# A change to a kernel

A Trainium2 kernel in raw Bass. Each change is traced through the code before it is run; then its result is given, and at the end why.

## The inputs

From the reference program:

~~~python
D_MODEL = 1024
BATCH = 1
SEQ = 512
DEPTH = 1
DEC_BATCH = 8
DEC_SEQ = 8
PAST_LEN = 4096
PAGE_SIZE = 128
H_M = 4
DH_M = D_MODEL // (2 * H_M)
W_M = H_M * DH_M
H_F = 8
DH_F = D_MODEL // (2 * H_F)
W_F = H_F * DH_F
D_MIX = W_M + W_F
N_IN = 4 * W_M + 2 * H_M + 3 * W_F + H_F
D_FF = -(-8 * D_MODEL // (3 * 256)) * 256
CHUNK = 128
Q_BLOCK = 128
FOX_F_BIAS = 4.0
EPS = 1e-6
kernel_name = 'hymba_mlstm_fox_decode_step'
_drawn_inputs = setup_inputs
def setup_inputs(seed: int = 0) -> dict:
    key = jax.random.key(seed)
    ks = jax.random.split(key, 24)
    n_pages = PAST_LEN // PAGE_SIZE
    n_pool = (DEC_BATCH * n_pages * 5) // 4
    nrm = lambda kk, shape, s=1.0: s * jax.random.normal(kk, shape, jnp.float32)
    return {
        'x_prompt': nrm(ks[0], (BATCH, SEQ, D_MODEL)),
        'x_sample': nrm(ks[1], (DEC_BATCH, DEC_SEQ, D_MODEL)),
        'cache_fox_k': nrm(ks[2], (DEPTH, n_pool, PAGE_SIZE, H_F, DH_F)),
        'cache_fox_v': nrm(ks[3], (DEPTH, n_pool, PAGE_SIZE, H_F, DH_F)),
        'cache_fox_logf': jax.nn.log_sigmoid(nrm(ks[4], (DEPTH, n_pool, PAGE_SIZE, H_F)) + FOX_F_BIAS),
        'page_table': jax.random.permutation(ks[5], n_pool)[: DEC_BATCH * n_pages].reshape(DEC_BATCH, n_pages).astype(jnp.int32),
        'state_mlstm_C': nrm(ks[6], (DEPTH, DEC_BATCH, H_M, DH_M, DH_M), 0.5),
        'state_mlstm_n': nrm(ks[7], (DEPTH, DEC_BATCH, H_M, DH_M), 0.5),
        'state_mlstm_m': nrm(ks[8], (DEPTH, DEC_BATCH, H_M)),
        'norm_mix_g': 1.0 + nrm(ks[9], (DEPTH, D_MODEL), 0.01),
        'w_in': nrm(ks[10], (DEPTH, D_MODEL, N_IN), D_MODEL ** -0.5),
        'b_m_igate': nrm(ks[11], (DEPTH, H_M), 0.1),
        'b_m_fgate': jnp.linspace(3.0, 6.0, H_M)[None, :] + nrm(ks[12], (DEPTH, H_M), 0.1),
        'b_f_fgate': FOX_F_BIAS + nrm(ks[13], (DEPTH, H_F), 0.1),
        'mlstm_head_g': 1.0 + nrm(ks[14], (DEPTH, W_M), 0.01),
        'w_out': nrm(ks[15], (DEPTH, D_MIX, D_MODEL), D_MIX ** -0.5),
        'norm_ffn_g': 1.0 + nrm(ks[16], (DEPTH, D_MODEL), 0.01),
        'w_gate': nrm(ks[17], (DEPTH, D_MODEL, D_FF), D_MODEL ** -0.5),
        'w_up': nrm(ks[18], (DEPTH, D_MODEL, D_FF), D_MODEL ** -0.5),
        'w_down': nrm(ks[19], (DEPTH, D_FF, D_MODEL), D_FF ** -0.5),
        'norm_final_g': 1.0 + nrm(ks[20], (D_MODEL,), 0.01),
    }
def setup_inputs(seed=0):
    import zlib
    import numpy as np
    out = dict(_drawn_inputs(seed))
    spreads = {}
    factors = {'cache_fox_logf': 3.644,
     'norm_mix_g': 2.931,
     'mlstm_head_g': 8.0,
     'norm_ffn_g': 8.0,
     'norm_final_g': 5.872}
    for name, (base, spread) in spreads.items():
        noise = np.random.default_rng([zlib.crc32(name.encode()), seed]).standard_normal(out[name].shape)
        drawn = base * np.exp(spread * noise) if base else spread * noise
        out[name] = jnp.asarray(drawn.astype(out[name].dtype))
    for name, factor in factors.items():
        out[name] = (out[name] * factor).astype(out[name].dtype)
    return out
~~~

## The kernel

This version passes the check below. Parts that the changes do not touch are left out, as marked.

~~~python
from contextlib import ExitStack
import numpy as np
import concourse.bass as bass
from concourse import mybir
F32 = mybir.dt.float32
F32R = mybir.dt.float32r
I32 = mybir.dt.int32
ALU = mybir.AluOpType
ACT = mybir.ActivationFunctionType
AX = mybir.AxisListType
P = 128
D = 1024
KT = D // P
SEQ, DB, DS = 512, 8, 8
NS = DB * DS
T = SEQ + NS
TH = T // 2
ST = SEQ // P
HM, DM = 4, 128
HF, DF = 8, 64
NJ = HF // 2
# ... lines 22 to 27 left out
PAST = PAGES * PAGE
EPS = 1e-6
NEG = -1e30
ROWS_F, ROWS_FF = 32, 64
GR = ROWS_FF + HF
QM, KM, VM, OM, QF, KF, VF = 0, 4, 8, 12, 16, 20, 24
NT_IN = 28
# ... lines 35 to 47 left out
def constants():
    s, t = np.arange(P)[:, None], np.arange(P)[None, :]
    causal_t = np.where(s <= t, 0.0, NEG)
    causal_n = np.where(t <= s, 0.0, NEG)
    s6, t6 = np.arange(NS)[:, None], np.arange(NS)[None, :]
    causal_s = np.full((P, NS), NEG)
    causal_s[:NS] = np.where((s6 <= t6) & (s6 // DS == t6 // DS), 0.0, NEG)
    block = np.zeros((P, DB))
    block[:NS] = s6 // DS == np.arange(DB)[None, :]
    new_mask = np.full((P, DB, NS), NEG)
    for b in range(DB):
        for q in range(DS):
            for h in range(HF):
# ... lines 61 to 68 stand in the diff
    sel8[np.arange(HF), np.arange(HF)] = 1.0
    selq = np.repeat(np.eye(HF), DS, axis=1)
    reset = np.ones(T)
    reset[0] = 0.0
    reset[SEQ::DS] = 0.0
    rows = np.zeros((HF, HM * P + HF * P + NS + 2 * T))
    rows[:HM, :HM * P] = sel4.reshape(HM, -1)
    rows[:, HM * P:HM * P + HF * P] = sel8.reshape(HF, -1)
    rows[:, HM * P + HF * P:HM * P + HF * P + NS] = selq
# ... lines 78 to 84 stand in the diff
    with ctx:
        def sb(name, shape, dt=F32):
            return ctx.enter_context(nc.sbuf_tensor(name, shape, dt))
        def sem(name):
            return ctx.enter_context(nc.semaphore(name))
        PS = ctx.enter_context(nc.psum_tensor("PS", [P, 8, 512], F32))
        wide = sb("wide", [P, WIDE_COLS])
        rowc = sb("rowc", [HF, ROW_COLS])
        gains = sb("gains", [P, 3 * KT + HM])
        epsc = sb("epsc", [P, 1])
        o = 0
        ident = wide[:, o:o + P]; o += P
        causal_t = wide[:, o:o + P]; o += P
        causal_n = wide[:, o:o + P]; o += P
        causal_s = wide[:, o:o + NS]; o += NS
        block_of = wide[:, o:o + DB]; o += DB
# ... lines 101 to 107 stand in the diff
        selq = rowc[:, o:o + NS]; o += NS
        keep = rowc[:, o:o + T]; o += T
        drop = rowc[:, o:o + T]
        qbd = sb("qbd", [P, 2, NJ, NS])
        kf_new = sb("kf_new", [P, NJ, NS])
        qf_new = sb("qf_new", [P, NJ, NS])
        vf_new = sb("vf_new", [NS, HF * DF])
        bias_new = sb("bias_new", [NS, DB, NS])
        ptab = sb("ptab", [1, DB * PAGES], I32)
        pidx = sb("pidx", [P, 2], I32)
        pgs = sb("pgs", [P, 2, HF])
        gbias = sb("gbias", [GR, 1])
        wg = sb("wg", [P, KT, GR])
        m_top = sb("m_top", [HM, T])
        emt = sb("emt", [HM, T])
        winter = sb("winter", [HM, NS])
        ca = sb("ca", [ROWS_F + HM, T])
        cat = sb("cat", [P, ST + 1, ROWS_F + HM])
        lff = sb("lff", [HF, T])
        ncf = sb("ncf", [HF, T])
        mst = sb("mst", [HM, DB])
        dec = sb("dec", [HM, DB])
        nml = sb("nml", [HM, 1])
        mout = sb("mout", [HM, 1 + DB])
        decb = sb("decb", [P, HM, DB])
        nst = sb("nst", [P, HM, DB])
        nnew = sb("nnew", [P, HM, DB])
        ctp = sb("ctp", [P, HM, DM + 1])
        smx = sb("smx", [NS, CH])
        snm = sb("snm", [NS, 2])
        ssum = sb("ssum", [NS, CH])
        sri = sb("sri", [P, 2])
        osb = sb("osb", [P, HF * DF])
        fmx = sb("fmx", [P, 5, ST])
        base = -(-nc.sbuf_base // 32) * 32
        arena = sb("arena", [P, ARENA])
        assert nc.sbuf_base == base + 4 * ARENA
        at = [0]
        def take(words):
            at[0] += words
            assert at[0] <= ARENA, at[0]
            return arena[:, at[0] - words:at[0]]
# ... lines 150 to 160 left out
        mixT = xT
# ... lines 162 to 166 left out
        PT = take(NT_IN * T).rearrange("p (n t) -> p n t", n=NT_IN)
        at[0] = X_AT
        lg = take(2 * HF * PAGE).rearrange("p (a h k) -> p a h k", a=2, h=HF)
        gu, gd = (take(T)[0:GR] for _ in range(2))
        at[0] = ROWS_AT
        gx, ge = (take(T)[0:GR] for _ in range(2))
        li, lfm, bm, mt, mprev, a0 = (take(T)[0:HM] for _ in range(6))
        at[0] = ACT_AT
        sq = take(2 * T).rearrange("p (a t) -> p a t", a=2)
        rb = take(T)
        at[0] = H_AT
        knat, vnat, fnat = (take((ST + 1) * 512).rearrange("p (i c) -> p i c", i=ST + 1) for _ in range(3))
        at[0] = W_AT
        ctm = take(HM * DB * DM).rearrange("p (h b v) -> p h b v", h=HM, b=DB)
# ... lines 181 to 196 stand in the diff
        ncm = take(512).rearrange("p (i s) -> p i s", i=ST)
        pts = take(2 * 512).rearrange("p (i s) -> p i s", i=2)
        at[0] = H_AT
        scp = take(ST * 512).rearrange("p (i s) -> p i s", i=ST)
        pp = take(ST * 512).rearrange("p (i s) -> p i s", i=ST)
        assert at[0] <= H_AT + 2 * (ST + 1) * 512
        at[0] = H_AT
        kring = [take(PC * NJ * P).rearrange("p (g j k) -> p g j k", g=PC, j=NJ) for _ in range(4)]
# ... lines 205 to 215 left out
        bias = [take(PAST) for _ in range(2)]
        at[0] = W_AT
        w_raw = [take(WSLOT) for _ in range(2)]
# ... lines 219 to 223 left out
        stage = take(2 * T).rearrange("p (a t) -> p a t", a=2)
        bscr = nc.dram_tensor("bias_scratch", [DB, HF, PAST], F32, kind="Internal").ap()
        names = """const_in x_in0 x_in1 x_in2 x_in3 x_again small_in state_in idx_in lg_in w_in0 w_in1
            k_in0 k_in1 k_in2 k_in3 k_first0 k_first1 k_first2 k_first3
            v_last0 v_last1 v_last2 v_last3 v_in0 v_in1 v_in2 v_in3 bias_in0 bias_in1 bias_out out_dma zeroed
            sq_ready sq_used root_done rinv_done h_ready
# ... lines 230 to 237 stand in the diff
            y_ready y_out passed""".split()
        S = {n: sem(n) for n in names}
        x_in = [S[f"x_in{i}"] for i in range(4)]
        w_in = [S["w_in0"], S["w_in1"]]
        k_in = [S[f"k_in{i}"] for i in range(4)]
        v_in = [S[f"v_in{i}"] for i in range(4)]
# ... lines 244 to 246 left out
        def pair(b):
            return PS[:, b:b + 2, 0:TH]
        def halves(ap):
            return ap.rearrange("p (a t) -> p a t", a=2)
# ... lines 251 to 267 left out
        def _(sp):
            for i in range(4):
                sp.dma_start(xT[:, 2 * i:2 * i + 2, :], A["x"][:, 2 * i:2 * i + 2, :]).then_inc(x_in[i], 16)
            sp.dma_start(wide[:, :], A["wide"]).then_inc(S["const_in"], 16)
            sp.dma_start(rowc[:, :], A["rows"]).then_inc(S["const_in"], 16)
            sp.dma_start(gains[:, :], A["gains"]).then_inc(S["const_in"], 16)
            sp.dma_start(wg[:, :, :], A["wgate"]).then_inc(S["small_in"], 16)
            sp.dma_start(gbias[:, :], A["gbias"]).then_inc(S["small_in"], 16)
            sp.dma_start(ptab[:, :], A["ptab"]).then_inc(S["small_in"], 16)
            sp.dma_start(mst[:, :], A["m"]).then_inc(S["small_in"], 16)
            sp.dma_start(nst[:, :, :], A["n"]).then_inc(S["small_in"], 16)
# ... lines 279 to 294 left out
            sp.dma_start(ctm[:, :, :, :], A["C"]).then_inc(S["state_in"], 16)
# ... lines 296 to 301 left out
            def load_bias(b, par, wait):
                if wait:
                    sp.wait_ge(S["sc_evac"], (b - 1) * CH)
                for h in range(HF):
                    src = bass.AP(bscr.tensor, b * (HF * PAST) + h * PAST, [[0, DS], [1, PAST]])
                    sp.dma_start(bias[par][h * DS:(h + 1) * DS, :], src).then_inc(bias_in[par], 16)
            sp.wait_ge(S["small_in"], 5 * 16)
            sp.wait_ge(S["bias_out"], 8 * 16)
# ... lines 310 to 312 left out
            sp.wait_ge(S["out_dma"], 16 * OUT_EARLY)
# ... lines 314 to 333 left out
            def x_again():
                sp.wait_ge(S["mixed"], KT)
                sp.dma_start(xT[:, :, :], A["x"]).then_inc(S["x_again"], 16)
# ... lines 337 to 342 left out
            for kt in range(KT):
                sp.wait_ge(S["y_ready"], kt + 1)
                sp.dma_start(A["o_y"][:, kt, :], y[:, kt, :]).then_inc(S["y_out"], 16)
            sp.wait_ge(S["y_out"], KT * 16)
        @blk.gpsimd
        def _(pool):
            nc.gpsimd.memset(epsc[:, :], EPS).then_inc(S["zeroed"], 1)
            nc.gpsimd.memset(ca[:, :], 0.0).then_inc(S["zeroed"], 1)
            nc.gpsimd.memset(qbd[:, :, :, :], 0.0).then_inc(S["zeroed"], 1)
            pool.dma_start(pidx[:, :], A["pidx"]).then_inc(S["idx_in"], 16)
# ... lines 353 to 365 left out
            for half in range(2):
                nc.gpsimd.indirect_dma_start(
                    lg[:, half, :, :].rearrange("p h k -> p (h k)"), None, A["logf"],
                    bass.IndirectOffsetOnAxis(ap=pidx[:, half:half + 1], axis=0)).then_inc(S["lg_in"], 16)
            split_lows(NT_IN, w_raw_in, w_hi_in, w_lo_in, WT, 0, first=1)
            pool.wait_ge(S["page_done"], 1)
            for b in range(DB):
                pool.dma_start(bscr[b].rearrange("h (g k) -> g h k", g=PAGES),
                               lg[(b % 4) * PAGES:(b % 4 + 1) * PAGES, b // 4, :, :]).then_inc(S["bias_out"], 16)
            pool.wait_ge(S["rows_ready"], 1)
            pool.dma_start(A["o_logf"], lff[:, :]).then_inc(S["out_dma"], 16)
            pool.dma_start(A["o_m"], mout[:, :]).then_inc(S["out_dma"], 16)
            pool.wait_ge(S["tile_evac"], NT_IN)
            pool.dma_start(A["o_kf"], PT[:, KF:KF + NJ, :]).then_inc(S["out_dma"], 16)
            pool.dma_start(A["o_vf"], PT[:, VF:VF + NJ, :]).then_inc(S["out_dma"], 16)
            pool.wait_ge(S["ct_out"], HM)
            pool.dma_start(A["o_C"], ctm[:, :, :, :]).then_inc(S["out_dma"], 16)
            pool.dma_start(A["o_n"], nnew[:, :, :]).then_inc(S["out_dma"], 16)
            pool.dma_start(A["o_Cp"], ctp[:, :, :]).then_inc(S["out_dma"], 16)
            pool.wait_ge(S["new_copied"], 2)
            pool.wait_ge(S["zeroed"], 3)
            def queries(b, par):
                if not (isinstance(b, int) and b < 2):
                    pool.wait_ge(S["sc_done"], (b - 1) * CH)
                for p2 in range(2):
                    rows = slice(p2 * DF, p2 * DF + DF)
                    dst = stepped(qbd[rows, par, :, :], p2 * DS, [[NS + 2 * DS, NJ], [1, DS]])
                    nc.gpsimd.tensor_copy(dst, qf_new[rows, :, bass.ds(b * DS, DS)]).then_inc(S["q_ready"], 1)
# ... lines 394 to 398 left out
            pool.wait_ge(S["out_dma"], 16 * OUT_EARLY)
# ... lines 400 to 426 left out
        def _(act):
# ... lines 428 to 434 left out
            def split_high(u, s, raw, hi, words, first=False):
# ... lines 436 to 439 left out
                a.copy(hi[s][:, 0:words], raw[s][:, 0:words]).then_inc(S["wh_ready"], 1)
            def normalised(n):
                for kt in range(KT):
                    act.wait_ge(S["nh_ready"], n * KT + kt + 1)
                    a.copy(h_hi[:, kt, :], sq[:, kt % 2, :]).then_inc(S["nhi_ready"], 1)
# ... lines 445 to 451 left out
            def projected(i, ahead):
                for t in range(4):
# ... lines 454 to 458 left out
                    a.copy(dst, pair(2 * t)).then_inc(S["tile_evac"], 1)
# ... lines 460 to 465 left out
            a.activation(winter[:, :], mprev[:, SEQ:T], ACT.Exp)
            a.activation(dec[:, :], dec[:, :], ACT.Exp)
            a.activation(ca[0:HM, 0:SEQ], a0[:, 0:SEQ], ACT.Exp, bias=nml[:, 0:1])
            a.activation(ca[0:HM, SEQ:T], a0[:, SEQ:T], ACT.Exp).then_inc(S["rows_act"], 1)
            act.wait_ge(S["rows_act"], 1)
            for n in range(1, 3 * (ST + 1), 2):
                rows = P if n % (ST + 1) < ST else NS
                dst = (knat, vnat, fnat)[n // (ST + 1)]
                act.wait_ge(S["nat_done"], n + 1)
                a.copy(dst[0:rows, n % (ST + 1), :], PS[0:rows, n % 4, :]).then_inc(S["nat_out_s"], 1)
            a.activation(PT[:, OM:OM + HM, :], PT[:, OM:OM + HM, :], ACT.Sigmoid).then_inc(S["sig_ready"], 1)
            act.wait_ge(S["cat_evac"], 2)
# ... lines 478 to 491 stand in the diff
                    act.wait_ge(S["mg_ready"], n + 1)
                    if n >= 2:
                        act.wait_ge(S["mst_ready"], n - 1)
                    ab = cat[0:rows, i, ROWS_F + h:ROWS_F + h + 1]
                    e = a.activation(me[0:rows, n % 2, 0:w], gm[0:rows, n % 2, 0:w], ACT.Exp, bias=ab)
# ... lines 497 to 511 stand in the diff
                    act.wait_ge(S["f_max"], ST * h)
                a.copy(ncb, PS[:, 0, :]).then_inc(S["fb_evac"], 1)
            for h in range(HF):
                if h == 0:
                    fox_biases(0)
                for i in range(ST):
# ... lines 518 to 521 left out
                    a.activation(pp[:, i, 0:w], scp[:, i, 0:w], ACT.Exp, bias=fmx[:, 2, i:i + 1],
# ... lines 523 to 525 left out
                for j in range(ST):
# ... lines 527 to 530 left out
                    a.copy(pts[:, j % 2, j * P:SEQ], PS[:, 5 + j % 2, j * P:SEQ]).then_inc(S["ft_evac"], 1)
                act.wait_ge(S["fo_done"], (h + 1) * ST)
                rows = slice((h % 2) * DF, (h % 2) * DF + DF)
                a.copy(mixT[rows, NJ + h // 2, 0:SEQ], PS[0:DF, 7, :]).then_inc(S["fo_evac"], 1)
            act.wait_ge(S["fo_done"], HF * ST)
            act.wait_ge(S["out_dma"], 16 * OUT_EARLY)
            act.wait_ge(S["new_copied"], 3)
            a.copy(vn_hi[0:NS, :], vf_new[:, :]).then_inc(S["vh_ready"], 1)
            def sample(b):
                first = isinstance(b, int) and b == 0
                for c in range(CH + 1):
                    if c < CH:
# ... lines 543 to 549 left out
                        a.activation(probs[0:NS, c % 3, 0:n], scores[0:NS, c * 512:c * 512 + n], ACT.Exp,
                                     bias=snm[:, 1:2], accum_out=ssum[:, c:c + 1]).then_inc(S["p_ready"], 1)
# ... lines 552 to 579 left out
            for kt in range(KT):
                a.copy(h_hi[:, kt, :], mixT[:, kt, :]).then_inc(S["nhi_ready"], 1)
# ... lines 582 to 591 left out
            for r, n in enumerate(ROUNDS):
                def hidden(i, ahead, u0=u0, f0=f0):
                    for t in range(2):
# ... lines 595 to 600 left out
                        a.activation(halves(stage[:, t, :]), pair(4 * t), ACT.Silu).then_inc(S["silu_done"], 1)
# ... lines 602 to 616 left out
        def _(dve):
            v = nc.vector
            def square(kt, u, t):
# ... lines 620 to 622 left out
                v.tensor_tensor(stage[:, t, :], x_tile, x_tile, ALU.mult).then_inc(S["sq_ready"], 1)
            def norm(n, highs):
                dve.wait_ge(S["root_done"], n + 1)
                v.reciprocal(rb, rb).then_inc(S["rinv_done"], 1)
                dve.wait_ge(S["rinv_done"], n + 1)
                def scaled(kt, out, done):
                    v.scalar_tensor_tensor(out=out, in0=xT[:, kt, :],
                                           scalar=gains[:, n * KT + kt:n * KT + kt + 1],
                                           in1=rb, op0=ALU.mult, op1=ALU.mult).then_inc(S[done], 1)
# ... lines 632 to 699 left out
            v.tensor_scalar(ncf[:, :], ncf[:, :], -1.0, None, ALU.mult).then_inc(S["rows_ready"], 1)
            dve.wait_ge(S["lg_in"], 32)
            for half in range(2):
                for h in range(HF):
                    last = v.tensor_tensor_scan(lg[:, half, h, :], ones, lg[:, half, h, :], 0.0, ALU.mult, ALU.add)
            last.then_inc(S["page_step"], 1)
# ... lines 706 to 708 left out
            for half in range(2):
                last = v.scalar_tensor_tensor(
# ... lines 711 to 713 left out
            last.then_inc(S["page_done"], 1)
# ... lines 715 to 720 left out
            v.tensor_copy(qf_new[:, :, :], PT[:, QF:QF + NJ, SEQ:T]).then_inc(S["new_copied"], 1)
            v.tensor_copy(kf_new[:, :, :], PT[:, KF:KF + NJ, SEQ:T]).then_inc(S["new_copied"], 1)
# ... lines 723 to 731 left out
            v.tensor_copy(cat[0:NS, ST, :], PS[0:NS, 4, ST * R:(ST + 1) * R]).then_inc(S["cat_evac"], 1)
# ... lines 733 to 741 left out
            dve.wait_ge(S["bias_out"], 8 * 16)
            dve.wait_ge(S["out_dma"], 16 * 4)
            mdv = [0]
            def mstep(ins):
                mdv[0] += 1
                ins.then_inc(S["mdv"], 1)
                dve.wait_ge(S["mdv"], mdv[0])
            def weigh(h, i):
                n = h * (ST + 1) + i
                rows, w = (P, SEQ - i * P) if i < ST else (NS, NS)
                dve.wait_ge(S["me_ready"], n + 1)
                dve.wait_ge(S["ms_done"], n + 1)
                if n >= 2:
# ... lines 755 to 774 stand in the diff
                    if n >= 2:
                        dve.wait_ge(S["me_ready"], n - 1)
                    v.tensor_tensor(gm[0:rows, n % 2, 0:w], nmb[0:rows, i * P:i * P + w],
                                    causal_t if i < ST else causal_s[0:NS, :], ALU.add)\
                        .then_inc(S["mg_ready"], 1)
# ... lines 780 to 811 stand in the diff
                ins.then_inc(S["f_dve"], 1)
                dve.wait_ge(S["f_dve"], fd[0])
            for h in range(HF):
                dve.wait_ge(S["fb_evac"], h + 1)
                fstep(v.tensor_tensor(ncm[:, :, :], ncb.rearrange("p (i s) -> p i s", i=ST),
                                      causal_n.unsqueeze(1).broadcast_to([P, ST, P]), ALU.add))
# ... lines 818 to 830 left out
                for i in range(ST):
                    dve.wait_ge(S["f_exp"], h * ST + i + 1)
                    fstep(v.reciprocal(fmx[:, 4, i:i + 1], fmx[:, 3, i:i + 1]))
                    v.tensor_scalar(pp[:, i, 0:(i + 1) * P], pp[:, i, 0:(i + 1) * P], fmx[:, 4, i:i + 1], None,
                                    ALU.mult).then_inc(S["f_pn"], 1)
# ... lines 836 to 839 left out
            dve.wait_ge(S["out_dma"], 16 * OUT_EARLY)
# ... lines 841 to 843 left out
            def score(b, par, c):
# ... lines 845 to 856 left out
                else:
                    nb = bias_new[:, bass.ds(b, 1), :].rearrange("p a k -> p (a k)")
                    v.tensor_tensor(chunk, PS[0:NS, c % 3, 0:n], nb, ALU.add).then_inc(S["sc_evac"], 1)
# ... lines 860 to 872 left out
            def sample(b, par, qk, pv, ot):
# ... lines 874 to 887 left out
                if qk:
# ... lines 889 to 894 left out
                    v.tensor_scalar(snm[:, 1:2], snm[:, 0:1], -1.0, None, ALU.mult).then_inc(S["mx_ready"], 1)
                if pv:
                    low_probs(b - 1, NCH)
                    dve.wait_ge(S["p_ready"], b * CH)
                    v.tensor_reduce(sri[0:NS, 0:1], ssum[:, :], AX.X, ALU.add).then_inc(S["sum_read"], 1)
                    dve.wait_ge(S["sum_read"], b * 1)
                    v.reciprocal(sri[0:NS, 1:2], sri[0:NS, 0:1])
                    v.reciprocal(sri[NS:2 * NS, 1:2], sri[0:NS, 0:1]).then_inc(S["sum_ready"], 1)
# ... lines 903 to 920 left out
            def residual(u0, evacuated, squares=None):
                with dve.Fori(0, KT // 2) as i:
                    for t in range(2):
                        dve.wait_ge(S["unit_done"], i * 2 + (u0 + t + 1))
                        dst = xT[:, bass.ds(i * 2 + t, 1), :].rearrange("p a (g t) -> p (a g) t", g=2)
                        v.tensor_tensor(dst, pair(2 * t), dst, ALU.add).then_inc(S["tile_evac"], 1)
# ... lines 927 to 952 left out
        def _(pe):
            mm = nc.tensor.matmul
            def ssq(n, kt, t):
                pe.wait_ge(S["sq_ready"], kt + (n * KT + 1))
                for g in range(2):
                    last = mm(PS[:, 4 + g, 0:TH], ones, stage[:, t, g * TH:(g + 1) * TH],
                              start=(isinstance(kt, int) and kt == 0), stop=(isinstance(kt, int) and kt == KT - 1))
                last.then_inc(S["sq_used"], 1)
            def product_step(bk, hi, lo, x_hi, x_lo, kt, kts):
                for n, (w, x) in enumerate(((hi, x_hi), (hi, x_lo), (lo, x_hi))):
                    for g in range(2):
                        last = mm(PS[:, bk + g, 0:TH], w(kt), x[:, kt, g * TH:(g + 1) * TH],
                                  start=(kt == 0 and n == 0), stop=(kt == kts - 1 and n == 2))
                return last
            def product(bk, hi, lo, x_hi, x_lo, kts):
                for kt in range(kts):
                    last = product_step(bk, hi, lo, x_hi, x_lo, kt, kts)
# ... lines 970 to 977 left out
            for kt in range(KT + 2):
                if kt < KT:
                    pe.wait_ge(S["nh_ready"], kt + 1)
                    for g in range(2):
                        last = mm(PS[0:GR, 6 + g, 0:TH], wg[:, kt, :], sq[:, kt % 2, g * TH:(g + 1) * TH],
                                  start=(kt == 0), stop=(kt == KT - 1))
                    last.then_inc(S["wg_used"], 1)
                if kt >= 2:
# ... lines 986 to 988 left out
                    for t in range(2):
                        last = product_step(2 * t, weight_tile(w_hi_in, t, 0, KT), weight_tile(w_lo_in, t, 0, KT),
                                            h_hi, h_lo, kt - 2, KT)
                        if kt - 2 == KT - 1:
                            last.then_inc(S["unit_done"], 1)
# ... lines 994 to 1011 left out
            for n in range(3 * (ST + 1)):
# ... lines 1013 to 1016 left out
                for c in range(4):
                    last = nc.tensor.transpose(PS[0:w, n % 4, c * P:(c + 1) * P], PT[:, t0 + c, i * P:i * P + w],
                                               ident)
                last.then_inc(S["nat_done"], 1)
# ... lines 1021 to 1025 left out
                nc.tensor.transpose(PS[0:w, 4, i * R:(i + 1) * R], ca[:, i * P:i * P + w], ident[0:R, 0:R])
            pe.wait_ge(S["page_done"], 1)
            for h in range(HM):
                mm(PS[:, 5, 32 + h * DB:32 + (h + 1) * DB], sel4[:, h * P:(h + 1) * P], dec[:, :],
                   start=True, stop=True)
            mm(PS[0:NS, 5, 64:64 + NS], selq, ncf[:, SEQ:T], start=True, stop=True).then_inc(S["cat_done"], 1)
            pe.wait_ge(S["cat_evac"], 2)
# ... lines 1033 to 1098 stand in the diff
                    pe.wait_ge(S["fb_evac"], h)
                mm(PS[:, 0, :], sel8[:, h * P:(h + 1) * P], ncf[:, 0:SEQ], start=True, stop=True)\
                    .then_inc(S["fb_done"], 1)
                for i in range(ST):
                    if h:
                        pe.wait_ge(S["f_max"], (h - 1) * ST + i + 1)
                    mm(PS[:, 1 + i, 0:(i + 1) * P], PT[rows, QF + h // 2, i * P:(i + 1) * P],
                       PT[rows, KF + h // 2, 0:(i + 1) * P], start=True, stop=True).then_inc(S["fs_done"], 1)
            def fox_outputs(h):
                def turn(j):
# ... lines 1109 to 1111 left out
                    for t in range(j, ST):
                        last = nc.tensor.transpose(PS[:, 5 + j % 2, t * P:(t + 1) * P], pp[:, t, j * P:(j + 1) * P],
                                                   ident)
                    last.then_inc(S["ft_done"], 1)
# ... lines 1116 to 1138 left out
            def keys_by_queries(b, par, c):
# ... lines 1140 to 1150 left out
                for j in range(NJ):
                    keys = kring[c % 4][:, :, j, :] if c < NCH else kf_new[:, j, :]
                    last = mm(PS[0:NS, c % 3, 0:w], qbd[:, par, j, :], keys, start=(j == 0), stop=(j == NJ - 1))
                last.then_inc(S["sc_done"], 1)
            def turn_probs(b, c):
# ... lines 1156 to 1159 left out
                for g in range(PC if c < NCH else 1):
                    w = P if c < NCH else NS
                    last = nc.tensor.transpose(PS[0:w, 3 + c % 3, g * NS:(g + 1) * NS],
                                               probs[0:NS, c % 3, g * P:g * P + w], ident[0:NS, 0:NS])
                last.then_inc(S["pt_done"], 1)
            def values(b, c):
# ... lines 1166 to 1168 left out
                if c < NCH:
                    for g in range(PC):
# ... lines 1171 to 1173 left out
                        last = mm(PS[:, 6, :], p_t[c % 3][:, g, :], v_lo[c % 4][:, g, :], start=False, stop=False)
                else:
                    mm(PS[:, 6, :], p_t[c % 3][0:NS, 0, :], vn_hi[0:NS, :], start=False, stop=False)
                    last = mm(PS[:, 6, :], p_t[c % 3][0:NS, 0, :], vn_lo[0:NS, :], start=False, stop=True)
                last.then_inc(S["pv_done"], 1)
            def turn_out(b):
# ... lines 1180 to 1182 left out
                for j in range(NJ):
                    last = mm(PS[:, 7, j * NS:(j + 1) * NS], osb[:, j * P:(j + 1) * P], fold, start=True, stop=True)
                last.then_inc(S["ot_done"], 1)
# ... lines 1186 to 1221 left out
            for n in ROUNDS:
                def hidden(i, u0=u0, f0=f0):
                    for s in range(2):
# ... lines 1225 to 1228 left out
                        for kt in range(KT):
                            if first and s == 0:
                                pe.wait_ge(S["h_ready"], KT + kt + 1)
                            for t in range(2):
                                last = product_step(4 * s + 2 * t, weight_tile(w_hi, s, t, KT),
                                                    weight_tile(w_lo, s, t, KT), h_hi, h_lo, kt, KT)
                                if kt == KT - 1:
                                    last.then_inc(S[("gate_done", "unit_done")[t]], 1)
# ... lines 1237 to 1245 left out
def kernel(**inputs):
# ... lines 1247 to 1265 left out
    wide, rows = constants()
# ... lines 1267 to 1301 left out
    A = {k: nc.dram_tensor("in_" + k, a.shape, mybir.dt.from_np(a.dtype), kind="ExternalInput").ap()
         for k, a in arrays.items()}
    for k, s in outs.items():
        A[k] = nc.dram_tensor(k, s, F32, kind="ExternalOutput").ap()
# ... lines 1306 to 1322 left out
~~~

## The check

Each version is built for the chip and then run in the instruction-level simulator with its race detector on. The run must end, and the outputs must be finite and agree with the reference within bounds. A version can fail by a data race, a semaphore race, a deadlock, NaN or inf, wrong values, a read of memory that it has not written, or a refusal by the build. The simulator fills memory that was never written with NaN and refuses most reads of bytes that still belong to an earlier tile. The race detector takes semaphore waits and drains, with what follows from them, as order. Queue order serves between TensorE's matmuls and transposes, except in the row-tile case below; on another engine it does not order a compute instruction's write after an earlier compute instruction's read, whatever the distance. It also counts as data races, when nothing orders them, two engines on one PSUM bank and 32-partition quadrant, reads included; two matmuls from different row tiles of one tiling mode into one bank and quadrant; and two Pool instructions in which different Q7 cores both read or both write the same 16 partitions, the cores being counted from each operand's start partition. A wait on an engine's compute instruction covers its earlier compute instructions. Most reads of SBUF or PSUM bytes last written under another tensor's name are refused, padding included.

## Change 1, to the kernel above

~~~diff
--- before.py
+++ after.py
@@ -61,8 +61,10 @@
                 new_mask[h * DS + q, b, b * DS:b * DS + q + 1] = 0.0
     suffix = (s >= t) & (s // PAGES == t // PAGES)
     fold = np.concatenate([np.eye(NS), np.eye(NS)])
+    one_at = np.zeros((P, 2 * HM - 1))
+    one_at[:, HM - 1] = 1.0
     wide = np.concatenate([np.eye(P), causal_t, causal_n, causal_s, block, new_mask.reshape(P, -1),
-                           suffix, np.ones((P, P)), fold], axis=1).astype(np.float32)
+                           suffix, np.ones((P, P)), fold, one_at], axis=1).astype(np.float32)
     sel4 = np.zeros((HM, HM, P))
     sel4[np.arange(HM), np.arange(HM)] = 1.0
     sel8 = np.zeros((HF, HF, P))
@@ -78,7 +80,7 @@
     rows[:, HM * P + HF * P + NS:HM * P + HF * P + NS + T] = reset
     rows[:, HM * P + HF * P + NS + T:] = (1.0 - reset) * NEG
     return wide, rows.astype(np.float32)
-WIDE_COLS = 3 * P + NS + DB + DB * NS + 2 * P + NS
+WIDE_COLS = 3 * P + NS + DB + DB * NS + 2 * P + NS + 2 * HM - 1
 ROW_COLS = HM * P + HF * P + NS + 2 * T
 def build(nc, A):
     ctx = ExitStack()
@@ -101,7 +103,8 @@
         new_mask = wide[:, o:o + DB * NS].rearrange("p (b k) -> p b k", b=DB); o += DB * NS
         suffix = wide[:, o:o + P]; o += P
         ones = wide[:, o:o + P]; o += P
-        fold = wide[:, o:o + NS]
+        fold = wide[:, o:o + NS]; o += NS
+        one_at = wide[:, o:o + 2 * HM - 1]
         o = 0
         sel4 = rowc[0:HM, o:o + HM * P]; o += HM * P
         sel8 = rowc[:, o:o + HF * P]; o += HF * P
@@ -181,16 +184,19 @@
         at[0] = ROWS_AT
         me = take(2 * 512).rearrange("p (i t) -> p i t", i=2)
         mstt = take(2 * 512).rearrange("p (i t) -> p i t", i=2)
-        da = take(T); dr = take(T); hh = take(T)
         gm = take(2 * P).rearrange("p (i t) -> p i t", i=2)
+        hs = take(HM * T).rearrange("p (h t) -> p h t", h=HM)
         at[0] = PT_AT + VM * T
-        nmb = take(T); emb = take(T); hs = take(T)
+        nmb = take(T)
         vw = take(ST * (P + 1)).rearrange("p (i c) -> p i c", i=ST)
+        den, rden = (take(T)[0:HM] for _ in range(2))
         assert at[0] <= PT_AT + OM * T
         at[0] = PT_AT + VF * T
-        wib = take(NS); nq = take(NS); ts1 = take(NS); ts2 = take(NS); hn = take(NS)
+        wib = take(2 * NS).rearrange("p (i t) -> p i t", i=2)
+        nq = take(NS); ts1 = take(NS)
         wm = take(DB)
         vmk = take(DB * P).rearrange("p (b v) -> p b v", b=DB)
+        rnorm = take(T)[0:HM]
         assert at[0] <= ROWS_AT
         at[0] = ROWS_AT
         ncb = take(512)
@@ -230,8 +236,8 @@
             gate_evac gate_step gate_act rows_ready rows_act wg_used page_step page_sum page_done
             unit_done gate_done tile_evac silu_done act_ready act_hi_done act_done wh_ready wl_ready nh_ready nhi_ready mixed sig_ready qk_scaled new_copied
             nat_done nat_out_v nat_out_s cat_done cat_evac newb_ready
-            mb_done mb_evac vw_ready mg_ready me_ready ms_done mst_ready mnd_done mint_done mden_ready
-            mda_ready mdv hs_ready mss_done mroot mmix ct_done ct_out
+            mb_done mb_evac vw_ready mg_ready me_ready ms_done mst_ready mnd_done mint_done num_out hn_ready
+            squared den_abs mdv mss_done ms2_ready mroot mf_ready mf_done mmix ct_done ctp_out ct_out
             fb_done fb_evac fs_done f_dve f_max f_exp f_pn ft_done ft_evac fo_done fo_evac
             q_ready sc_done sc_evac max_step mx_ready p_ready pt_done ph_ready pl_ready vh_ready vl_ready vn_ready
             sum_read sum_ready pv_done o_ready ot_done ot_evac
@@ -478,14 +484,20 @@
             act.wait_ge(S["nat_out_v"], 8)
             act.wait_ge(S["nat_out_s"], 7)
             act.wait_ge(S["out_dma"], 16 * 4)
+            act.wait_ge(S["bias_out"], 8 * 16)
+            def head_rows(h):
+                act.wait_ge(S["mb_done"], h + 1)
+                if h >= 2:
+                    act.wait_ge(S["hn_ready"], h - 1)
+                a.activation(halves(nmb), pair(0), ACT.Copy, scale=-1.0).then_inc(S["mb_evac"], 1)
+                a.copy(wib[:, h % 2, :], PS[:, 1, TH:TH + NS]).then_inc(S["mb_evac"], 1)
+            def square_head(h):
+                act.wait_ge(S["hn_ready"], h + 1)
+                act.wait_ge(S["num_out"], h + 1)
+                a.activation(hs[:, h, :], mixT[:, h, :], ACT.Square).then_inc(S["squared"], 1)
+            head_rows(0)
             for h in range(HM):
-                act.wait_ge(S["mb_done"], h + 1)
-                if h:
-                    act.wait_ge(S["mmix"], h)
-                a.activation(halves(nmb), pair(0), ACT.Copy, scale=-1.0).then_inc(S["mb_evac"], 1)
-                a.copy(halves(emb), pair(2)).then_inc(S["mb_evac"], 1)
-                a.copy(wib, PS[:, 3, TH:TH + NS]).then_inc(S["mb_evac"], 1)
-                act.wait_ge(S["mb_evac"], 3 * h + 3)
+                act.wait_ge(S["mb_evac"], 2 * h + 2)
                 for i in range(ST + 1):
                     n = h * (ST + 1) + i
                     rows, w = (P, P) if i < ST else (NS, NS)
@@ -497,15 +509,21 @@
                     if i < ST - 1:
                         e = a.activation(me[:, n % 2, P:SEQ - i * P], nmb[:, (i + 1) * P:SEQ], ACT.Exp, bias=ab)
                     e.then_inc(S["me_ready"], 1)
+                if h + 1 < HM:
+                    head_rows(h + 1)
                 act.wait_ge(S["mnd_done"], h * (ST + 1) + ST)
-                a.activation(da[:, 0:SEQ], PS[:, 7, :], ACT.Abs).then_inc(S["mda_ready"], 1)
-                act.wait_ge(S["mden_ready"], h + 1)
-                a.activation(da[:, SEQ:T], ts2, ACT.Abs).then_inc(S["mda_ready"], 1)
-                act.wait_ge(S["mss_done"], h + 1)
-                a.activation(halves(dr), pair(0), ACT.Sqrt, bias=epsc[:, 0:1], scale=1.0 / DM)\
-                    .then_inc(S["mroot"], 1)
-            act.wait_ge(S["mmix"], HM)
-            act.wait_ge(S["ct_out"], HM)
+                a.copy(mixT[:, h, 0:SEQ], PS[:, 6, :]).then_inc(S["num_out"], 1)
+                act.wait_ge(S["ct_done"], 2 * h + 1)
+                a.copy(ctp[:, h, :], PS[:, 4, 0:P + 1]).then_inc(S["ctp_out"], 1)
+                if h:
+                    square_head(h - 1)
+            a.activation(den[:, 0:SEQ], PS[0:HM, 7, :], ACT.Abs).then_inc(S["den_abs"], 1)
+            square_head(HM - 1)
+            a.activation(den[:, SEQ:T], den[:, SEQ:T], ACT.Abs).then_inc(S["den_abs"], 1)
+            act.wait_ge(S["ms2_ready"], 1)
+            a.activation(rnorm, rnorm, ACT.Sqrt, bias=epsc[0:HM, 0:1], scale=1.0 / DM).then_inc(S["mroot"], 1)
+            act.wait_ge(S["ct_done"], 2 * HM)
+            act.wait_ge(S["mst_ready"], HM * (ST + 1))
             def fox_biases(h):
                 act.wait_ge(S["fb_done"], h + 1)
                 if h:
@@ -755,20 +773,16 @@
                     dve.wait_ge(S["mnd_done"], n - 1)
                 v.tensor_tensor(mstt[0:rows, n % 2, 0:w], PS[0:rows, 4 + n % 2, 0:w], me[0:rows, n % 2, 0:w],
                                 ALU.mult).then_inc(S["mst_ready"], 1)
+            def states(h):
+                v.tensor_tensor(ctm[:, h], ctm[:, h], decb[:, h, :].unsqueeze(2).broadcast_to([P, DB, P]), ALU.mult)
+                mstep(v.tensor_tensor(nnew[:, h, :], nst[:, h, :], decb[:, h, :], ALU.mult))
+                dve.wait_ge(S["ct_done"], 2 * h + 2)
+                c2 = ctm[:, h].rearrange("p (a b) v -> p a (b v)", a=2)
+                v.tensor_tensor(c2, PS[:, 2:4, :], c2, ALU.add)
+                v.tensor_tensor(nnew[:, h, :], PS[:, 0, TH + 2 * NS:TH + 2 * NS + DB], nnew[:, h, :], ALU.add)\
+                    .then_inc(S["ct_out"], 1)
             for h in range(HM):
-                dve.wait_ge(S["mb_evac"], 3 * (h + 1))
-                if h:
-                    dve.wait_ge(S["ct_done"], 2 * h)
-                mstep(v.tensor_scalar(wm[0:NS, :], block_of[0:NS, :], cat[0:NS, ST, h:h + 1], None, ALU.mult))
-                v.tensor_tensor(vw[:, :, 0:P], vnat[:, 0:ST, h * P:(h + 1) * P],
-                                cat[:, 0:ST, h:h + 1].broadcast_to([P, ST, P]), ALU.mult)
-                v.tensor_copy(vw[:, :, P], cat[:, 0:ST, h])
-                v.tensor_tensor(vmk[0:NS], vnat[0:NS, ST, h * P:(h + 1) * P].unsqueeze(1).broadcast_to([NS, DB, P]),
-                                wm[0:NS, :].unsqueeze(2).broadcast_to([NS, DB, P]), ALU.mult)
-                v.tensor_tensor(nq.rearrange("p (b q) -> p b q", b=DB),
-                                PT[:, QM + h, SEQ:T].rearrange("p (b q) -> p b q", b=DB),
-                                nst[:, h, :].unsqueeze(2).broadcast_to([P, DB, DS]), ALU.mult)\
-                    .then_inc(S["vw_ready"], 1)
+                dve.wait_ge(S["mb_evac"], 2 * (h + 1))
                 for i in range(ST + 1):
                     n = h * (ST + 1) + i
                     rows, w = (P, P) if i < ST else (NS, NS)
@@ -780,32 +794,48 @@
                     if i >= 1:
                         weigh(h, i - 1)
                 weigh(h, ST)
+                if h:
+                    states(h - 1)
+                mstep(v.tensor_scalar(wm[0:NS, :], block_of[0:NS, :], cat[0:NS, ST, h:h + 1], None, ALU.mult))
+                v.tensor_tensor(vw[:, :, 0:P], vnat[:, 0:ST, h * P:(h + 1) * P],
+                                cat[:, 0:ST, h:h + 1].broadcast_to([P, ST, P]), ALU.mult)
+                v.tensor_copy(vw[:, :, P], cat[:, 0:ST, h])
+                v.tensor_tensor(vmk[0:NS], vnat[0:NS, ST, h * P:(h + 1) * P].unsqueeze(1).broadcast_to([NS, DB, P]),
+                                wm[0:NS, :].unsqueeze(2).broadcast_to([NS, DB, P]), ALU.mult)
+                v.tensor_tensor(nq.rearrange("p (b q) -> p b q", b=DB),
+                                PT[:, QM + h, SEQ:T].rearrange("p (b q) -> p b q", b=DB),
+                                nst[:, h, :].unsqueeze(2).broadcast_to([P, DB, DS]), ALU.mult)\
+                    .then_inc(S["vw_ready"], 1)
                 dve.wait_ge(S["mint_done"], h + 1)
-                v.tensor_tensor(ts1, PS[:, 2, 0:NS], wib, ALU.mult)
-                mstep(v.tensor_tensor(ts2, PS[:, 3, 0:NS], wib, ALU.mult))
-                dve.wait_ge(S["mnd_done"], (h + 1) * (ST + 1))
-                v.tensor_tensor(ts2, PS[:, 1, 0:NS], ts2, ALU.add).then_inc(S["mden_ready"], 1)
-                v.tensor_tensor(hn, PS[:, 0, 0:NS], ts1, ALU.add)
-                dve.wait_ge(S["mda_ready"], 2 * (h + 1))
-                mstep(v.tensor_tensor(da, da, emb, ALU.max))
-                mstep(v.reciprocal(dr, da))
-                v.tensor_tensor(hh[:, 0:SEQ], PS[:, 6, :], dr[:, 0:SEQ], ALU.mult)
-                mstep(v.tensor_tensor(hh[:, SEQ:T], hn, dr[:, SEQ:T], ALU.mult))
-                v.tensor_tensor(hs, hh, hh, ALU.mult).then_inc(S["hs_ready"], 1)
-                dve.wait_ge(S["ct_done"], 2 * h + 1)
-                v.tensor_copy(ctp[:, h, :], PS[:, 4, 0:P + 1])
-                v.tensor_tensor(ctm[:, h], ctm[:, h], decb[:, h, :].unsqueeze(2).broadcast_to([P, DB, P]), ALU.mult)
-                mstep(v.tensor_tensor(nnew[:, h, :], nst[:, h, :], decb[:, h, :], ALU.mult))
-                dve.wait_ge(S["ct_done"], 2 * h + 2)
-                c2 = ctm[:, h].rearrange("p (a b) v -> p a (b v)", a=2)
-                v.tensor_tensor(c2, PS[:, 2:4, :], c2, ALU.add)
-                v.tensor_tensor(nnew[:, h, :], PS[:, 5, 0:DB], nnew[:, h, :], ALU.add).then_inc(S["ct_out"], 1)
-                dve.wait_ge(S["mroot"], h + 1)
-                mstep(v.reciprocal(dr, dr))
-                mstep(v.scalar_tensor_tensor(out=hh, in0=hh, scalar=gains[:, 3 * KT + h:3 * KT + h + 1], in1=dr,
-                                             op0=ALU.mult, op1=ALU.mult))
-                v.tensor_tensor(mixT[:, h, :], hh, PT[:, OM + h, :], ALU.mult).then_inc(S["mmix"], 1)
-            dve.wait_ge(S["mmix"], HM)
+                v.tensor_tensor(ts1, PS[:, 0, TH + NS:TH + 2 * NS], wib[:, h % 2, :], ALU.mult)
+                carried = (rden if h else den)[:, SEQ:T]
+                mstep(v.tensor_tensor(carried, PS[0:HM, 1, TH + 2 * NS:TH + 3 * NS], winter[:, :], ALU.mult))
+                if h:
+                    mstep(v.tensor_tensor(den[:, SEQ:T], den[:, SEQ:T], carried, ALU.add))
+                mstep(v.tensor_tensor(den[:, SEQ:T], PS[0:HM, 1, TH + NS:TH + 2 * NS], den[:, SEQ:T], ALU.add))
+                v.tensor_tensor(mixT[:, h, SEQ:T], PS[:, 0, TH:TH + NS], ts1, ALU.add).then_inc(S["hn_ready"], 1)
+            states(HM - 1)
+            dve.wait_ge(S["den_abs"], 2)
+            mstep(v.tensor_tensor(den, den, emt[:, :], ALU.max))
+            mstep(v.reciprocal(rden, den))
+            mstep(v.tensor_tensor(rnorm, rden, rden, ALU.mult))
+            dve.wait_ge(S["mss_done"], 1)
+            v.tensor_tensor(halves(rnorm), PS[0:HM, 5:7, 0:TH], halves(rnorm), ALU.mult).then_inc(S["ms2_ready"], 1)
+            for h in range(HM):
+                dve.wait_ge(S["squared"], h + 1)
+                last = v.scalar_tensor_tensor(out=mixT[:, h, :], in0=mixT[:, h, :],
+                                              scalar=gains[:, 3 * KT + h:3 * KT + h + 1], in1=PT[:, OM + h, :],
+                                              op0=ALU.mult, op1=ALU.mult)
+            mstep(last)
+            dve.wait_ge(S["mroot"], 1)
+            mstep(v.reciprocal(rnorm, rnorm))
+            v.tensor_tensor(rnorm, rnorm, rden, ALU.mult).then_inc(S["mf_ready"], 1)
+            for h in range(HM):
+                dve.wait_ge(S["mf_done"], h + 1)
+                v.tensor_tensor(halves(mixT[:, h, :]), halves(mixT[:, h, :]), pair((5, 2)[h % 2]), ALU.mult)\
+                    .then_inc(S["mmix"], 1)
+            dve.wait_ge(S["mnd_done"], HM * (ST + 1))
+            dve.wait_ge(S["ct_done"], 2 * HM)
             fd = [0]
             def fstep(ins):
                 fd[0] += 1
@@ -1033,66 +1063,83 @@
             pe.wait_ge(S["nat_out_v"], 8)
             pe.wait_ge(S["nat_out_s"], 7)
             pe.wait_ge(S["state_in"], 16)
+            def head_rows(h):
+                hc = slice(h * P, (h + 1) * P)
+                for g in range(2):
+                    mm(PS[:, g, 0:TH], sel4[:, hc], m_top[:, g * TH:(g + 1) * TH], start=True, stop=True)
+                mm(PS[:, 1, TH:TH + NS], sel4[:, hc], winter[:, :], start=True, stop=True)\
+                    .then_inc(S["mb_done"], 1)
+            def logits(h, i):
+                n = h * (ST + 1) + i
+                if n >= 2:
+                    pe.wait_ge(S["mst_ready"], n - 1)
+                if h and i == 0:
+                    pe.wait_ge(S["ctp_out"], h)
+                rows = P if i < ST else NS
+                end = SEQ if i < ST else T
+                mm(PS[0:rows, 4 + n % 2, 0:end - i * P], PT[:, KM + h, i * P:i * P + rows],
+                   PT[:, QM + h, i * P:end], start=True, stop=True).then_inc(S["ms_done"], 1)
+            def outputs(h, i):
+                n, hc, row = h * (ST + 1) + i, slice(h * P, (h + 1) * P), one_at[:, HM - 1 - h:2 * HM - 1 - h]
+                pe.wait_ge(S["mst_ready"], n + 1)
+                if h and i == 0:
+                    pe.wait_ge(S["num_out"], h)
+                    pe.wait_ge(S["hn_ready"], h)
+                if i < ST:
+                    mm(PS[:, 6, i * P:SEQ], vnat[:, i, hc], mstt[:, n % 2, 0:SEQ - i * P],
+                       start=(i == 0), stop=(i == ST - 1))
+                    mm(PS[0:HM, 7, i * P:SEQ], row, mstt[:, n % 2, 0:SEQ - i * P],
+                       start=(h == 0 and i == 0), stop=(h == HM - 1 and i == ST - 1)).then_inc(S["mnd_done"], 1)
+                else:
+                    mm(PS[:, 0, TH:TH + NS], vnat[0:NS, ST, hc], mstt[0:NS, n % 2, 0:NS], start=True, stop=True)
+                    mm(PS[0:HM, 1, TH + NS:TH + 2 * NS], row[0:NS, :], mstt[0:NS, n % 2, 0:NS],
+                       start=True, stop=True).then_inc(S["mnd_done"], 1)
+            head_rows(0)
             for h in range(HM):
                 hc = slice(h * P, (h + 1) * P)
-                if h:
-                    pe.wait_ge(S["mroot"], h)
-                    pe.wait_ge(S["ct_out"], h)
-                    pe.wait_ge(S["hs_ready"], h)
-                for g in range(2):
-                    mm(PS[:, g, 0:TH], sel4[:, hc], m_top[:, g * TH:(g + 1) * TH], start=True, stop=True)
-                    mm(PS[:, 2 + g, 0:TH], sel4[:, hc], emt[:, g * TH:(g + 1) * TH], start=True, stop=True)
-                mm(PS[:, 3, TH:TH + NS], sel4[:, hc], winter[:, :], start=True, stop=True)\
-                    .then_inc(S["mb_done"], 1)
-                def logits(i):
-                    n = h * (ST + 1) + i
+                logits(h, 0)
+                logits(h, 1)
+                for i in range(ST + 1):
                     if i >= 2:
-                        pe.wait_ge(S["mst_ready"], n - 1)
-                    rows = P if i < ST else NS
-                    end = SEQ if i < ST else T
-                    mm(PS[0:rows, 4 + n % 2, 0:end - i * P], PT[:, KM + h, i * P:i * P + rows],
-                       PT[:, QM + h, i * P:end], start=True, stop=True).then_inc(S["ms_done"], 1)
-                def outputs(i):
-                    n = h * (ST + 1) + i
-                    pe.wait_ge(S["mst_ready"], n + 1)
-                    if i < ST:
-                        mm(PS[:, 6, i * P:SEQ], vnat[:, i, hc], mstt[:, n % 2, 0:SEQ - i * P],
-                           start=(i == 0), stop=(i == ST - 1))
-                        mm(PS[:, 7, i * P:SEQ], ones, mstt[:, n % 2, 0:SEQ - i * P],
-                           start=(i == 0), stop=(i == ST - 1)).then_inc(S["mnd_done"], 1)
-                    else:
-                        mm(PS[:, 0, 0:NS], vnat[0:NS, ST, hc], mstt[0:NS, n % 2, 0:NS], start=True, stop=True)
-                        mm(PS[:, 1, 0:NS], ones[0:NS, :], mstt[0:NS, n % 2, 0:NS], start=True, stop=True)\
-                            .then_inc(S["mnd_done"], 1)
-                logits(0)
-                logits(1)
-                pe.wait_ge(S["mb_evac"], 3 * (h + 1))
+                        logits(h, i)
+                    if i >= 1:
+                        outputs(h, i - 1)
+                outputs(h, ST)
+                if h + 1 < HM:
+                    head_rows(h + 1)
                 pe.wait_ge(S["vw_ready"], h + 1)
                 for b in range(DB):
-                    mm(PS[:, 2, b * DS:(b + 1) * DS], ctm[:, h, b, :], PT[:, QM + h, SEQ + b * DS:SEQ + (b + 1) * DS],
-                       start=True, stop=True)
-                mm(PS[:, 3, 0:NS], ones, nq, start=True, stop=True).then_inc(S["mint_done"], 1)
-                for i in range(ST + 1):
-                    if i >= 2:
-                        logits(i)
-                    if i >= 1:
-                        outputs(i - 1)
-                outputs(ST)
+                    mm(PS[:, 0, TH + NS + b * DS:TH + NS + (b + 1) * DS], ctm[:, h, b, :],
+                       PT[:, QM + h, SEQ + b * DS:SEQ + (b + 1) * DS], start=True, stop=True)
+                mm(PS[0:HM, 1, TH + 2 * NS:TH + 3 * NS], one_at[:, HM - 1 - h:2 * HM - 1 - h], nq,
+                   start=True, stop=True).then_inc(S["mint_done"], 1)
                 for i in range(ST):
                     last = mm(PS[:, 4, 0:P + 1], knat[:, i, hc], vw[:, i, :], start=(i == 0), stop=(i == ST - 1))
                 last.then_inc(S["ct_done"], 1)
-                pe.wait_ge(S["mden_ready"], h + 1)
+                if h:
+                    pe.wait_ge(S["ct_out"], h)
                 for g in range(2):
                     mm(PS[:, 2 + g, :], knat[0:NS, ST, hc],
                        vmk[0:NS, 4 * g:4 * g + 4, :].rearrange("p b v -> p (b v)"), start=True, stop=True)
-                mm(PS[:, 5, 0:DB], knat[0:NS, ST, hc], wm[0:NS, :], start=True, stop=True)\
+                mm(PS[:, 0, TH + 2 * NS:TH + 2 * NS + DB], knat[0:NS, ST, hc], wm[0:NS, :], start=True, stop=True)\
                     .then_inc(S["ct_done"], 1)
-                pe.wait_ge(S["hs_ready"], h + 1)
+            pe.wait_ge(S["num_out"], HM)
+            for h in range(HM):
+                pe.wait_ge(S["squared"], h + 1)
                 for g in range(2):
-                    last = mm(PS[:, g, 0:TH], ones, hs[:, g * TH:(g + 1) * TH], start=True, stop=True)
-                last.then_inc(S["mss_done"], 1)
-            pe.wait_ge(S["mroot"], HM)
+                    last = mm(PS[0:HM, 5 + g, 0:TH], one_at[:, HM - 1 - h:2 * HM - 1 - h],
+                              hs[:, h, g * TH:(g + 1) * TH], start=(h == 0), stop=(h == HM - 1))
+            last.then_inc(S["mss_done"], 1)
+            pe.wait_ge(S["mf_ready"], 1)
             pe.wait_ge(S["ct_out"], HM)
+            for h in range(HM):
+                if h >= 2:
+                    pe.wait_ge(S["mmix"], h - 1)
+                for g in range(2):
+                    last = mm(PS[:, (5, 2)[h % 2] + g, 0:TH], sel4[:, h * P:(h + 1) * P],
+                              rnorm[:, g * TH:(g + 1) * TH], start=True, stop=True)
+                last.then_inc(S["mf_done"], 1)
+            pe.wait_ge(S["mmix"], HM)
             def fox_scores(h):
                 rows = slice((h % 2) * DF, (h % 2) * DF + DF)
                 if h:
~~~

### Trace

1. Hunks in order.
- constants, WIDE_COLS, views: `wide` gains 7 columns, `one_at`, with ones at column HM-1=3.
- Buffers: `hs` becomes HM*T, `da/dr/hh/emb/ts2/hn` go, and `den`, `rden`, `rnorm` and a two-slot `wib` come.
- Semaphores: `num_out`, `hn_ready`, `squared`, `den_abs`, `ms2_ready`, `mf_ready`, `mf_done`, `ctp_out` replace `mden_ready`, `mda_ready`, `hs_ready`.
- ACT: `head_rows(h+1)` is issued inside head h. It also copies the numerator (bank 6) and ctp (bank 4), and squares heads.
- DVE: `states(h-1)` moves into head h, after `weigh(h, ST)`. The final scaling is done for all heads after the loop.
- PE: `head_rows` uses banks 0 and 1. Sample outputs and carried terms go to columns TH and up of banks 0 and 1. Bank 7 accumulates over heads. The old `pe.wait_ge(S["mb_evac"], 3 * (h + 1))` is gone.

2. Does the space fit? With T=576, the rows area takes 1024+1024+256+2304=4608 words. That equals the 8*T that `gx, ge` and the six row tiles occupy there.
The V area takes 576+516+1152=2244, against 4*T=2304. The VF area takes 128+64+64+8+1024+576=1864, below its assert. `wide` grows by 28 bytes, and `base` is rounded up again. Nothing here stops the build on printed lines.

3. Are the columns legal? TH=288. Bank 0 uses 0:288, 288:352 (sample numerator), 352:416 (carried numerator) and 416:424 (n update). Bank 1 uses 0:288, 288:352 (winter), 352:416 and 416:480. All lie within 512.
The slice `one_at[:, 3-h:7-h]` is 4 wide: h=0 gives 3:7 with the one in output row 0, and h=3 gives 0:4 with the one in row 3. That selects row h. DVE reads each PSUM operand once per instruction, with the other input in SBUF, so the one-PSUM-input rule holds.

4. Does bank 7 accumulate correctly? At h=0, i=0 the matmul is `start` over 0:512. Later ones add to narrower ranges, and heads 1..3 add zeros to the other rows. `stop` falls at h=3, i=3. Nothing else in the printed loop writes bank 7 with start, so the sums are kept.

5. Is there a wait cycle? For head 0, PE `head_rows(0)` gives mb_done=1, ACT gives mb_evac=2, and logits, mg, me and mst proceed.
PE then issues `head_rows(1)`, giving mb_done=2, and waits for vw_ready=1. DVE gives that after `weigh(0, ST)`. Then come mint_done=1, ct_done=1 and ct_done=2. ACT reaches num_out=1 and ctp_out=1, and DVE reaches hn_ready=1.
Head 1: PE `logits(1,0)` needs ctp_out>=1 and `outputs(1,0)` needs num_out>=1 and hn_ready>=1, all given. DVE `states(0)` needs ct_done>=2, also given. PE then needs ct_out>=1, which comes from `states(0)`.
In the last head there is no `head_rows`. The tail chain den_abs=2, mss_done, ms2_ready, mroot, mf_ready, mf_done, mmix has every producer before its consumer. No cycle shows.

6. Who orders banks 0 and 1 between ACT and PE, with `head_rows(1)` in flight? ACT, after the exps of head 0, waits `mb_done` 2 and reads `pair(0)`, then `PS[:, 1, TH:TH + NS]`, giving mb_evac 3 and 4.
PE, after issuing `head_rows(1)`, waits only `pe.wait_ge(S["vw_ready"], h + 1)` = 1. It then writes `PS[:, 0, TH + NS + b * DS:...]` and `PS[0:HM, 1, TH + 2 * NS:...]`.
vw_ready=1 comes from DVE, whose waits on ACT and PE in head 0 up to there are mb_evac>=2 (head 0's evacuation), me_ready>=5, ms_done>=5 and mnd_done>=3. ACT increments me_ready to 5 before it starts `head_rows(1)`. No wait therefore carries mb_evac 3 or 4 to PE before the mint matmuls.
The columns are disjoint, but the bank and quadrants are the same. The Trainium skill's PSUM page says any two engines on one bank and quadrant collide even at disjoint columns. This pair is unordered.

7. Does DVE meet the same ACT reads? After mint_done>=1, DVE reads bank 0 for `ts1` and bank 1 for `carried`. mint_done follows only the PE matmuls, so ACT's evacuation for head 1 is again unordered with DVE's reads. Reads against reads count as well. DVE waits mb_evac>=4 only at the top of head 1, after these reads.

8. Is the deferred `states` read protected? In head 1, PE `outputs(1, ST)` waits mst_ready>=10 and writes bank 0 at TH:TH+NS, then `head_rows(2)` writes banks 0 and 1. Its earlier waits include hn_ready>=1 and num_out>=1.
DVE increments mst_ready to 10 in `weigh(1, ST)` and only then runs `states(0)`, which reads `PS[:, 0, TH + 2 * NS:TH + 2 * NS + DB]`. The matching `pe.wait_ge(S["ct_out"], h)` stands after `head_rows(2)`, the mint matmuls and the ctp matmuls. So this DVE read of bank 0 races the PE writes too.

9. Could the banks 2 and 3 updates be at fault? PE waits ct_out>=h before rewriting them, and DVE waits ct_done>=2h+2 before reading. That closes.
For bank 4, `logits(h,0)` or `logits(h,1)` picks it by n%2. `logits(h,0)` waits ctp_out>=h first. The ctp matmul in head h comes after `outputs(h, ST)` waited mst_ready for the whole head. Closed.
Bank 6 is guarded by num_out at i=0.

10. Is SBUF reuse ordered? `wib` has two slots, and ACT rewrites slot 0 for h=2 after hn_ready>=1, whose DVE instruction follows the `ts1` read. For `nmb`, ACT has seen mg_ready for all five gm reads before rewriting it.
`wm`, `vw`, `nq` and `vmk` for head 1 are rewritten after `states(0)` waited ct_done>=2. All these close.

11. Final mixing: `mf` uses pairs 5 and 2 alternately, and h>=2 waits mmix>=h-1. Banks 2 and 3 are free after ct_out>=HM, and banks 5 and 6 after ms2_ready through mf_ready. This closes.

12. Weighing: the build, the column layout, the accumulation and the wait chain look sound. The moved early `head_rows` lost its evacuation wait on PE, and the deferred `states` leaves a bank 0 read unguarded. Step 6 is met first, in head 0, and step 8 follows in head 1. The values would probably be right because the columns are disjoint, so the forecast failure is a race on PSUM banks 0 and 1.

Verdict before the run: it fails with a data race (chance of passing: 4 in 100).

### Result

The version failed with a data race.

~~~text
PsumBankConflict: PSUM bank conflict (core 0): PE WRITE(PS) and the earlier Activation READ(PS) both use PSUM bank 0, partitions 0-31, and nothing orders them: the earlier instruction is Activation instruction #91 and engine PE is only synchronized with Activation instructions through #90.
Prior Instruction I-7239 : ACT Activation wait:S[mb_done]>=2 out=[dt.float32@arena_set+24576:[[41536, 128], [1, 576]]] in=[dt.float32@PS_set:[[4096, 128], [512, 2], [1, 288]], 0, -1, 0] func=ActivationFunctionType.Copy  update:S[mb_evac]++1
Current Instruction I-10440 :  PE Matmult wait:S[vw_ready]>=1 out=[dt.float32@PS_set+352:[[4096, 128], [1, 8]]] in=[dt.float32@arena_set+20480:[[41536, 128], [1, 8]], dt.float32@arena_set+13824:[[41536, 128], [1, 128]]] start_tensor_calc=True stop_tensor_calc=True tile_size=(128, 128) tile_position=(0, 0) 
~~~

## Trying a fix

Step 6: PE I-10440 waits only `vw_ready`>=1 while Activation #91 reads bank 0. Waiting for `mb_evac` also closes step 7. Step 8 needs `ct_out` before sample outputs; likewise the bank-0 update needs `hn_ready`, and Pool's `ctp` output needs `ctp_out`, now that ACT writes it.

~~~diff
--- before.py
+++ after.py
@@ -386,4 +386,5 @@
             pool.dma_start(A["o_vf"], PT[:, VF:VF + NJ, :]).then_inc(S["out_dma"], 16)
             pool.wait_ge(S["ct_out"], HM)
+            pool.wait_ge(S["ctp_out"], HM)
             pool.dma_start(A["o_C"], ctm[:, :, :, :]).then_inc(S["out_dma"], 16)
             pool.dma_start(A["o_n"], nnew[:, :, :]).then_inc(S["out_dma"], 16)
@@ -1092,4 +1093,6 @@
                        start=(h == 0 and i == 0), stop=(h == HM - 1 and i == ST - 1)).then_inc(S["mnd_done"], 1)
                 else:
+                    if h:
+                        pe.wait_ge(S["ct_out"], h)
                     mm(PS[:, 0, TH:TH + NS], vnat[0:NS, ST, hc], mstt[0:NS, n % 2, 0:NS], start=True, stop=True)
                     mm(PS[0:HM, 1, TH + NS:TH + 2 * NS], row[0:NS, :], mstt[0:NS, n % 2, 0:NS],
@@ -1109,4 +1112,5 @@
                     head_rows(h + 1)
                 pe.wait_ge(S["vw_ready"], h + 1)
+                pe.wait_ge(S["mb_evac"], 2 * min(h + 2, HM))
                 for b in range(DB):
                     mm(PS[:, 0, TH + NS + b * DS:TH + NS + (b + 1) * DS], ctm[:, h, b, :],
@@ -1122,4 +1126,5 @@
                     mm(PS[:, 2 + g, :], knat[0:NS, ST, hc],
                        vmk[0:NS, 4 * g:4 * g + 4, :].rearrange("p b v -> p (b v)"), start=True, stop=True)
+                pe.wait_ge(S["hn_ready"], h + 1)
                 mm(PS[:, 0, TH + 2 * NS:TH + 2 * NS + DB], knat[0:NS, ST, hc], wm[0:NS, :], start=True, stop=True)\
                     .then_inc(S["ct_done"], 1)
~~~

Each bank 0 or 1 access now follows the other engines' earlier ones. ACT reaches `mb_evac` before it needs the mint matmuls; DVE reaches `ct_out` without the sample outputs and `hn_ready` without the n update, so no wait cycle appears. Space totals do not change. The remaining risk is reuse of the moved arena tiles at left-out lines, which the first race could have hidden; a pass is likelier than not. Chance of passing: 82 in 100.

The patched version passed the check.

The run bears out the `mb_evac` wait, since the reported conflict is gone; the patched version was not run on a chip. The other three waits are read from the code, and no run tested them alone. The patch cures the faults. From head 1 on, the sample outputs and `head_rows(h + 1)` no longer overlap `states(h - 1)`.

## Why change 1 failed

The deciding rule is in the check's text and the Trainium skill's PSUM page: two engines on one bank and quadrant must be ordered, even at disjoint columns. The first kernel had `pe.wait_ge(S["mb_evac"], 3 * (h + 1))` before these matmuls. On a chip, an actual overlap raises `PSUM_COLLISION` and colliding reads mostly return wrong data. No run shows whether the two overlap in time on a chip.

The trace in hindsight. Step 6 decided it: the early `head_rows(1)` copy against the first matmul behind `vw_ready`.

One side remark is false. Step 4 says "Later ones add to narrower ranges"; at i=0 of heads 1 to 3 the bank 7 matmul again covers 0:512. Its conclusion stands.

Step 7's overlap of ACT and DVE is real in the code, and the new `mb_evac` wait closes it through `mint_done`. Step 8's second fault was not reached by the failing run; the patched version closes it with `ct_out` before the sample outputs.

The trace missed at least two more unordered pairs. From head 0 on, PE writes the n update to bank 0 while DVE, released by `mint_done`, may still read bank 0 for `ts1` and the sample numerator. None of PE's waits before that write covers these reads, not even `ct_out` from head 1 on; the patched version waits for `hn_ready`. And Pool's `o_Cp` DMA waited only for `ct_out`, which does not follow ACT's last copy into `ctp`; the patched version adds `ctp_out`.

The pass supports steps 5 and 9 to 11 for the checker only; in step 5 the patch adds waits to the chain.

To carry over. When a PSUM producer is hoisted ahead of other work to prefetch the next iteration, check that each later access by another engine to the same bank and quadrant, reads included, is ordered after the new evacuation, even at disjoint columns. When a PSUM read is deferred, check it against the next iteration's accesses to that bank and quadrant by other engines. When a copy moves to another engine, check that each reader of its output is ordered after that engine's copy, directly or through other waits.
